# Reordering the last token tile's router steps on the Vector engine in `out_and_route`

A Trainium2 kernel in raw Bass, reviewed for correctness before it was run.

## The reference

~~~python
import jax, jax.numpy as jnp
from jax import lax
import numpy as np
D_MODEL = 1024
BATCH = 1
SEQ = 128
DEPTH = 2
DEC_BATCH = 1
DEC_SEQ = 512
PAST_LEN = 128
GRID_W = 64
N_EVEN = (DEPTH + 1) // 2
N_ODD = DEPTH // 2
HEAD_DIM = 64
NA_WIDTH = D_MODEL // 2
NA_HEADS = NA_WIDTH // HEAD_DIM
WIN_ROWS = 8
WIN_COLS = 16
FN_WIDTH = D_MODEL // 2
FN_GROUP_DIM = 64
FN_GROUPS = FN_WIDTH // FN_GROUP_DIM
SG_WIDTH = D_MODEL
SG_GROUPS = 4
SG_GROUP_DIM = SG_WIDTH // SG_GROUPS
CHUNK = 128
N_EXPERTS = 16
N_EXPERT_GROUPS = 4
EXPERTS_PER_GROUP = N_EXPERTS // N_EXPERT_GROUPS
TOP_K = 2
EXPERT_FF = D_MODEL // 4
EPS = 1e-6
NEG_INF = -1e30
kernel_name = "hybrid_natten_fnet_gmlp_moe_diffusion_step"
def rmsnorm(x, g):
    xf = x.astype(jnp.float32)
    y = xf * lax.rsqrt(jnp.mean(xf * xf, axis=-1, keepdims=True) + EPS)
    return (y * g.astype(jnp.float32)).astype(x.dtype)
def modulate(x, g, shift, scale):
    return rmsnorm(x, g) * (1 + scale) + shift
def ada_chunks(cond, w, b):
    m = jax.nn.silu(cond) @ w + b
    return jnp.split(m, 6, axis=-1)
def context_attention(q, k, v):
    s = jnp.einsum('bqhd,bkhd->bhqk', q, k).astype(jnp.float32) * (HEAD_DIM ** -0.5)
    p = jax.nn.softmax(s, axis=-1).astype(v.dtype)
    out = jnp.einsum('bhqk,bkhd->bqhd', p, v)
    return out.reshape(q.shape[0], q.shape[1], NA_WIDTH)
def neighbourhood_attention(q, k, v, k_ctx, v_ctx, rpb):
    B, L, H, Dh = q.shape
    rows = L // GRID_W
    wr = min(WIN_ROWS, rows)
    r = jnp.arange(rows)
    row_start = jnp.clip(r - wr // 2, 0, rows - wr)
    row_idx = row_start[:, None] + jnp.arange(wr)[None, :]
    col = jnp.arange(GRID_W)
    col_start = jnp.clip(col - WIN_COLS // 2, 0, GRID_W - WIN_COLS)
    col_valid = (col[None, :] >= col_start[:, None]) & (col[None, :] < col_start[:, None] + WIN_COLS)
    qg = q.reshape(B, rows, GRID_W, H, Dh)
    kg = k.reshape(B, rows, GRID_W, H, Dh)[:, row_idx]
    vg = v.reshape(B, rows, GRID_W, H, Dh)[:, row_idx]
    scale = HEAD_DIM ** -0.5
    s_lat = jnp.einsum('brqhd,brikhd->brhqik', qg, kg).astype(jnp.float32) * scale
    dr = row_idx - r[:, None] + (WIN_ROWS - 1)
    dc = jnp.clip(col[None, :] - col[:, None] + (WIN_COLS - 1), 0, 2 * WIN_COLS - 2)
    bias = rpb[:, dr[:, None, :, None], dc[None, :, None, :]]
    s_lat = s_lat + jnp.transpose(bias, (1, 0, 2, 3, 4)).astype(jnp.float32)[None]
    s_lat = jnp.where(col_valid[:, None, :], s_lat, NEG_INF).reshape(B, rows, H, GRID_W, wr * GRID_W)
    s_ctx = jnp.einsum('brqhd,bkhd->brhqk', qg, k_ctx).astype(jnp.float32) * scale
    p = jax.nn.softmax(jnp.concatenate([s_lat, s_ctx], axis=-1), axis=-1).astype(v.dtype)
    p_lat = p[..., :wr * GRID_W].reshape(B, rows, H, GRID_W, wr, GRID_W)
    p_ctx = p[..., wr * GRID_W:]
    out = (jnp.einsum('brhqik,brikhd->brqhd', p_lat, vg)
           + jnp.einsum('brhqk,bkhd->brqhd', p_ctx, v_ctx))
    return out.reshape(B, L, NA_WIDTH)
def fourier_mix(u):
    B, L, _ = u.shape
    uf = u.astype(jnp.float32).reshape(B, L, FN_GROUPS, FN_GROUP_DIM)
    y = jnp.fft.fft2(uf, axes=(1, 3), norm='ortho').real
    return y.reshape(B, L, FN_WIDTH).astype(u.dtype)
def spatial_gating(z, v_gain, w_s, b_s):
    B, L, _ = z.shape
    z = jax.nn.gelu(z)
    u, v = jnp.split(z, 2, axis=-1)
    v = rmsnorm(v.reshape(B, L, SG_GROUPS, SG_GROUP_DIM), v_gain.reshape(SG_GROUPS, SG_GROUP_DIM))
    vc = v.reshape(B, L // CHUNK, CHUNK, SG_GROUPS, SG_GROUP_DIM)
    s = jnp.einsum('gpq,bnqgd->bnpgd', w_s, vc) + b_s.T[:, :, None]
    return u * s.reshape(B, L, SG_WIDTH)
def moe(h, router_w, router_b, w_gate, w_up, w_down):
    B, L, D = h.shape
    t = h.reshape(B * L, D)
    scores = jax.nn.sigmoid((t @ router_w).astype(jnp.float32))
    sel = (scores + router_b.astype(jnp.float32)).reshape(-1, N_EXPERT_GROUPS, EXPERTS_PER_GROUP)
    group_score = lax.top_k(sel, TOP_K)[0].sum(-1)
    g_best = jnp.argmax(group_score, axis=-1)
    sel_in = jnp.take_along_axis(sel, g_best[:, None, None], axis=1)[:, 0]
    _, local = lax.top_k(sel_in, TOP_K)
    ids = g_best[:, None] * EXPERTS_PER_GROUP + local
    w = jnp.take_along_axis(scores, ids, axis=1)
    w = w / jnp.sum(w, axis=-1, keepdims=True)
    gates = jnp.sum(jax.nn.one_hot(ids, N_EXPERTS, dtype=jnp.float32) * w[..., None], axis=1).astype(h.dtype)
    hid = jax.nn.silu(jnp.einsum('nd,edf->nef', t, w_gate)) * jnp.einsum('nd,edf->nef', t, w_up)
    y = jnp.einsum('nef,efd->nd', hid * gates[:, :, None], w_down)
    return y.reshape(B, L, D)
def _trunk(x, cond, cache_k, cache_v, w):
    (ada_w, ada_b, norm1_g, norm2_g, na_w_in, na_w_out, q_gain, k_gain, rpb,
     sg_w_in, sg_w_out, sg_v_gain, sg_w_s, sg_b_s, router_w, router_b,
     moe_w_gate, moe_w_up, moe_w_down) = w
    is_context = cache_k is None
    ks, vs = [], []
    B, L, _ = x.shape
    for layer in range(DEPTH):
        sh1, sc1, g1, sh2, sc2, g2 = ada_chunks(cond, ada_w[layer], ada_b[layer])
        h = modulate(x, norm1_g[layer], sh1, sc1)
        if layer % 2 == 0:
            i = layer // 2
            proj = h @ na_w_in[i]
            q, k, v, u = jnp.split(proj, [NA_WIDTH, 2 * NA_WIDTH, 3 * NA_WIDTH], axis=-1)
            q = rmsnorm(q.reshape(B, L, NA_HEADS, HEAD_DIM), q_gain[i])
            k = rmsnorm(k.reshape(B, L, NA_HEADS, HEAD_DIM), k_gain[i])
            v = v.reshape(B, L, NA_HEADS, HEAD_DIM)
            if is_context:
                a = context_attention(q, k, v)
                ks.append(k)
                vs.append(v)
            else:
                a = neighbourhood_attention(q, k, v, cache_k[:, i], cache_v[:, i], rpb[i])
            mix = jnp.concatenate([a, fourier_mix(u)], axis=-1) @ na_w_out[i]
        else:
            j = layer // 2
            mix = spatial_gating(h @ sg_w_in[j], sg_v_gain[j], sg_w_s[j], sg_b_s[j]) @ sg_w_out[j]
        x = x + g1 * mix
        h = modulate(x, norm2_g[layer], sh2, sc2)
        x = x + g2 * moe(h, router_w, router_b, moe_w_gate[layer], moe_w_up[layer], moe_w_down[layer])
    return x, ks, vs
def setup_inputs(seed: int = 0) -> dict:
    key = jax.random.key(seed)
    ks = jax.random.split(key, 32)
    def nrm(k, shape, scale):
        return jax.random.normal(k, shape, jnp.float32) * scale
    D = D_MODEL
    return {
        "x_prompt": nrm(ks[0], (BATCH, SEQ, D), 1.0),
        "x_sample": nrm(ks[1], (DEC_BATCH, DEC_SEQ, D), 1.0),
        "cache_k": nrm(ks[2], (DEC_BATCH, N_EVEN, PAST_LEN, NA_HEADS, HEAD_DIM), 1.0),
        "cache_v": nrm(ks[3], (DEC_BATCH, N_EVEN, PAST_LEN, NA_HEADS, HEAD_DIM), 1.0),
        "c": nrm(ks[4], (DEC_BATCH, D), 1.0),
        "c_ctx": nrm(ks[5], (D,), 1.0),
        "ada_w": nrm(ks[6], (DEPTH, D, 6 * D), 0.5 * D ** -0.5),
        "ada_b": nrm(ks[7], (DEPTH, 6 * D), 0.02),
        "norm1_g": 1.0 + nrm(ks[8], (DEPTH, D), 0.1),
        "norm2_g": 1.0 + nrm(ks[9], (DEPTH, D), 0.1),
        "na_w_in": nrm(ks[10], (N_EVEN, D, 3 * NA_WIDTH + FN_WIDTH), D ** -0.5),
        "na_w_out": nrm(ks[11], (N_EVEN, NA_WIDTH + FN_WIDTH, D), (NA_WIDTH + FN_WIDTH) ** -0.5),
        "q_gain": 1.0 + nrm(ks[12], (N_EVEN, HEAD_DIM), 0.1),
        "k_gain": 1.0 + nrm(ks[13], (N_EVEN, HEAD_DIM), 0.1),
        "rpb": nrm(ks[14], (N_EVEN, NA_HEADS, 2 * WIN_ROWS - 1, 2 * WIN_COLS - 1), 0.1),
        "sg_w_in": nrm(ks[15], (N_ODD, D, 2 * SG_WIDTH), D ** -0.5),
        "sg_w_out": nrm(ks[16], (N_ODD, SG_WIDTH, D), SG_WIDTH ** -0.5),
        "sg_v_gain": 1.0 + nrm(ks[17], (N_ODD, SG_WIDTH), 0.1),
        "sg_w_s": nrm(ks[18], (N_ODD, SG_GROUPS, CHUNK, CHUNK), CHUNK ** -0.5),
        "sg_b_s": 1.0 + nrm(ks[19], (N_ODD, SG_GROUPS, CHUNK), 0.1),
        "router_w": nrm(ks[20], (D, N_EXPERTS), D ** -0.5),
        "router_b": nrm(ks[21], (N_EXPERTS,), 0.01),
        "moe_w_gate": nrm(ks[22], (DEPTH, N_EXPERTS, D, EXPERT_FF), D ** -0.5),
        "moe_w_up": nrm(ks[23], (DEPTH, N_EXPERTS, D, EXPERT_FF), D ** -0.5),
        "moe_w_down": nrm(ks[24], (DEPTH, N_EXPERTS, EXPERT_FF, D), EXPERT_FF ** -0.5),
    }
def reference(x_prompt, x_sample, cache_k, cache_v, c, c_ctx, ada_w, ada_b, norm1_g, norm2_g,
              na_w_in, na_w_out, q_gain, k_gain, rpb, sg_w_in, sg_w_out, sg_v_gain, sg_w_s, sg_b_s,
              router_w, router_b, moe_w_gate, moe_w_up, moe_w_down):
    w = (ada_w, ada_b, norm1_g, norm2_g, na_w_in, na_w_out, q_gain, k_gain, rpb,
         sg_w_in, sg_w_out, sg_v_gain, sg_w_s, sg_b_s, router_w, router_b,
         moe_w_gate, moe_w_up, moe_w_down)
    y_prompt, k_list, v_list = _trunk(x_prompt, c_ctx[None, None, :], None, None, w)
    k_ctx = jnp.stack(k_list, axis=1)
    v_ctx = jnp.stack(v_list, axis=1)
    y_sample, _, _ = _trunk(x_sample, c[:, None, :], cache_k, cache_v, w)
    return (y_prompt, y_sample, k_ctx, v_ctx)
_drawn_inputs = setup_inputs
def setup_inputs(seed=0):
    import zlib
    import numpy as np
    out = dict(_drawn_inputs(seed))
    spreads = {}
    factors = {'q_gain': 2.947, 'rpb': 7.827}
    for name, (base, spread) in spreads.items():
        noise = np.random.default_rng([zlib.crc32(name.encode()), seed]).standard_normal(out[name].shape)
        drawn = base * np.exp(spread * noise) if base else spread * noise
        out[name] = __import__('jax').numpy.asarray(drawn.astype(out[name].dtype))
    for name, factor in factors.items():
        out[name] = (out[name] * factor).astype(out[name].dtype)
    return out
~~~

## The kernel before

This version passed the check below.

Parts that the change does not touch are left out, as marked.

~~~python
from contextlib import ExitStack
import numpy as np
import concourse.bass as bass
from concourse import mybir
F32 = mybir.dt.float32
I32 = mybir.dt.int32
ALU = mybir.AluOpType
ACT = mybir.ActivationFunctionType
AX = mybir.AxisListType.X
P = 128
D = 1024
DC = D // P
GRID_W, GRID_R = 64, 8
TT = 5
TOK = TT * P
HEADS, HD = 8, 64
E, FF = 16, 256
SG = 4
EPS = 1e-6
NEG = -1e30
QUARTERS = [4, 5, 4, 3, 3, 2, 3, 5, 3, 2, 2, 6, 3, 3, 2, 2]
RANK_AT = [1, 3, 4, 5, 10, 6, 2, 7, 11, 12, 0, 8, 9, 13, 14]
QUARTER_AT = [sum(QUARTERS[:i]) for i in range(E)]
NPASS = sum(QUARTERS) // 4
RANKED = E - 1
MAXOV = 12
NTILE = NPASS + MAXOV
WSLOTS = 5
PLACES = 192
RING_BANKS = 5
ADA_N = 6 * D // 512
COLS_T = P // GRID_R
KEY_START = [0, 64, 192, 256]
BIAS_TYPE = [0, 1, 1, 2]
BAND = 256
W0 = [16, 8, 0]
UNITS = [(hp, 0, par) for hp in range(4) for par in range(2)]
UNITS += [(hp, qt, par) for hp in range(4) for qt in range(1, TT) for par in range(2)]
NCTX = HEADS
PAIRS = len(UNITS) // 2
PAIR_LAG = 2
P_BUFS, PT_BUFS = 6, 4
ADA_GROUPS = 3
ADA_AFTER = {(0, 1): [(0, 4), (0, 5)], (0, 2): [(0, 6)], (0, 3): [(0, 7), (0, 8)], (0, 4): [(0, 9), (0, 10)],
             (1, 0): [(0, 11)], (2, 0): [(1, 0)], (2, 2): [(1, 1)], (2, 3): [(1, 2)], (2, 4): [(1, 3)],
             (3, 0): [(1, 4)], (3, 1): [(1, 5), (1, 6)], (3, 2): [(1, 7)], (3, 3): [(1, 8)], (3, 4): [(1, 9)]}
ADA_FOURIER = {0: [(1, 10)], 1: [(1, 11)]}
IN_BZ, SPLIT = 4, 5
LOADS = [(("ada", 0, b), b) for b in range(4)]
# ... lines 50 to 55 left out
HALF = 512 // 2 + 1
RC_N = 281 + MAXOV + PLACES + NTILE + 4 * RANKED
TILE_STEPS = [("t", 0), ("p", 0), ("t", 1), ("t", 2), ("p", 1), ("t", 3), ("p", 2), ("t", 4), ("p", 3), ("p", 4)]
# ... lines 59 to 69 left out
TILES = plan_tiles()
FIRST_PASS = [QUARTER_AT[p] // 4 for p in range(E)]
LAST_PASS = [(QUARTER_AT[p] + QUARTERS[p] - 1) // 4 for p in range(E)]
# ... lines 73 to 82 left out
SLOT, FOLLOWS, OVERFLOW_AFTER = plan_slots()
FIRST_OVERFLOW = min(LAST_PASS[p] for p in OVERFLOW_AFTER)
# ... lines 85 to 149 left out
JOBS = plan_jobs()
JOB = {key: k for k, (key, _) in enumerate(JOBS)}
# ... lines 152 to 163 left out
JOB_BANK, SAME_BANK_BEFORE = plan_banks()
def build(nc, x_prompt, x_sample, cache_k, cache_v, c, c_ctx, ada_w, ada_b, norm1_g, norm2_g, na_w_in, na_w_out,
          q_gain, k_gain, rpb, sg_w_in, sg_w_out, sg_v_gain, sg_w_s, sg_b_s, router_w, router_b, moe_w_gate,
          moe_w_up, moe_w_down, dft, tables, mask, route_consts, y_prompt, y_sample, k_ctx, v_ctx):
    with ExitStack() as ctx:
        def sb(name, n):
            return ctx.enter_context(nc.sbuf_tensor(name, [P, n], F32))
        def sem(name):
            return ctx.enter_context(nc.semaphore(name))
        def dram(name, shape):
            return nc.dram_tensor(name, shape, F32, kind="Internal").ap()
        Xr, Hr, HTr = sb("x_res", TT * D), sb("h_tok", TT * D), sb("h_feat", DC * TOK)
        UV_N = 10240
        UV, RING, BZ, PS, SM = sb("uv", UV_N), sb("ring", 9 * 2048), sb("bz", 6144), sb("ps", 2560), sb("small", 472)
        X = Xr[:, :].rearrange("p (t d) -> p t d", t=TT)
        H = Hr[:, :].rearrange("p (t d) -> p t d", t=TT)
        HT = HTr[:, :].rearrange("p (c n) -> p c n", c=DC)
# ... lines 181 to 226 left out
        Z = UV[:, 0:4096].rearrange("p (h w) -> p h w", h=HEADS)
        mk = UV[:, 4096:4864].rearrange("p (y k r) -> p y k r", y=3, r=GRID_R)
        ZM = BZ[:, :].rearrange("p (h y k r) -> p h y k r", h=HEADS, y=3, r=GRID_R)
        junk = PS[:, 0:1024]
        V = UV[:, 0:2560].rearrange("p (t n) -> p t n", t=TT)
        U = UV[:, 2560:5120].rearrange("p (t n) -> p t n", t=TT)
        QT = UV[:, 5120:7680].rearrange("p (g n) -> p g n", g=4)
        KT = UV[:, 7680:10240].rearrange("p (g n) -> p g n", g=4)
# ... lines 235 to 258 left out
        XG = UV[:, 0:3072].rearrange("p (b n) -> p b n", b=3)
        XT = UV[:, 3072:6144].rearrange("p (b c n) -> p b c n", b=3, c=DC)
        YO = UV[:, 6144:9216].rearrange("p (b n) -> p b n", b=3)
# ... lines 262 to 306 left out
        bank = [ctx.enter_context(nc.psum_tensor(f"bank{i}", [P, 512], F32)) for i in range(8)]
# ... lines 308 to 362 left out
        OVN = ["gathered0", "gathered1", "gathered2", "in0", "in1", "in2", "xt_mm", "xt_act", "xt_dve", "gu_mm",
# ... lines 364 to 856 left out
            for v in range(PAIRS + PAIR_LAG):
                for par in range(2):
                    if v < PAIRS:
                        exponentials(2 * v + par)
                for par in range(2):
                    if v >= PAIR_LAG:
                        read_pt(2 * (v - PAIR_LAG) + par)
            out_and_route(0)
            act.wait_ge(y_zeroed, 16)
            experts(0)
            def norm_rows(t):
                act.wait_ge(x_out, t + 1)
                square_sum(2 * TT + t)
                act.wait_ge(rstd, 2 * TT + t + 1)
                nc.scalar.activation(H[:, t, :], X[:, t, :], ACT.Copy, scale=rs[:, t:t + 1]).then_inc(normed, 1)
            def gelu(b, t):
                key = ("p", 1, b, t)
                dst = V1 if b >= 2 else U1
                wait_job(act, key)
                nc.scalar.activation(dst[:, t, 512 * (b % 2):512 * (b % 2) + 512], jbank(key)[:, :],
                                     ACT.Gelu_apprx_tanh).then_inc(job_read_act, 1)
            scale_first(0, 0)
            scale_first(0, 1)
            norm_rows(0)
            scale_first(0, 2)
            read_tile(1, ("tt", 0, 0), 0)
            norm_rows(1)
            scale_first(0, 3)
            norm_rows(2)
            scale_first(0, 4)
            gelu(2, 0)
            read_tile(1, ("tt", 1, 0), 1)
            read_tile(1, ("tt", 2, 0), 2)
            norm_rows(3)
            gelu(2, 1)
            read_tile(1, ("tt", 3, 0), 3)
            norm_rows(4)
            gelu(2, 2)
            read_tile(1, ("tt", 4, 0), 4)
            gelu(2, 3)
            gelu(2, 4)
            act.wait_ge(sumsq, 3 * TT)
            act.dma_start(ws, sg_w_s[0].rearrange("g p q -> p g q")).then_inc(sg_in, 16)
            act.dma_start(vgain, sg_v_gain[0:1, :].to_broadcast([P, D])).then_inc(sg_in, 16)
            with nc.allow_non_contiguous_dma(reason="512 scalars, one per partition and group"):
                act.dma_start(bs, sg_b_s[0].rearrange("g p -> p g")).then_inc(sg_in, 16)
            for b in (3, 1, 0):
                for t in range(TT):
                    gelu(b, t)
            copy_job(("ws",), wst, jbank(("ws",))[:, :].rearrange("p (g n) -> p g n", g=SG))
            for t in range(TT):
                for h in range(2):
                    key = ("ut", t, h)
                    copy_job(key, HT[:, 4 * h:4 * h + 4, P * t:P * (t + 1)],
                             jbank(key)[:, :].rearrange("p (c n) -> p c n", c=4))
            out_and_route(1)
            experts(1)
            for t in range(TT):
                scale_first(1, t)
        @blk.vector
        def _(dve):
            steps = [0]
            def link(ins):
                steps[0] += 1
                ins.then_inc(dve_step, 1)
                dve.wait_ge(dve_step, steps[0])
            link(nc.vector.memset(nhalf, -0.5))
            for b in (5, 6):
                nc.vector.memset(bank[b][:, :], 0.0).then_inc(banks_zeroed, 1)
            def mean_square(k):
                t = k % TT
                dve.wait_ge(sumsq, k + 1)
                nc.vector.tensor_scalar(ms[:, t:t + 1], ss[:, t:t + 1], 1.0 / D, EPS, ALU.mult, ALU.add)\
                    .then_inc(meansq, 1)
            def finish_rows(layer, g):
                rows, gains = side_rows(layer, g)
                dve.wait_ge(side_in[layer][g], 32 if g == 1 else 64)
                dve.wait_ge(ada_mm, ADA_N * layer + 4 * g + 4)
                biased = nc.vector.tensor_tensor(rows, ada_bank(layer, g)[:, :], rows, ALU.add)
                if g == 1:
                    biased.then_inc(fin_done, 1)
                else:
                    link(biased)
                    scales = rows[:, 256:512] if g == 0 else rows[:, 0:256]
                    nc.vector.scalar_tensor_tensor(scales, scales, 1.0, gains, ALU.add, ALU.mult).then_inc(fin_done, 1)
            def set_mod1(layer):
                dve.wait_ge(modt_mm, 2 * layer + 1)
                for q in range(2):
                    nc.vector.tensor_copy(mod1[:, layer, q, :, :].rearrange("p k c -> p (k c)"),
                                          bank[7][:, :].rearrange("p (b r) -> p b r", r=32)[:, :, q]).then_inc(mod1_set, 1)
            for t in range(TT):
                mean_square(t)
            dve.wait_ge(small_in, 16 * 7)
            link(nc.vector.tensor_scalar(gcol[:, 0:1], gcol[:, 0:1], HD ** -0.5, None, ALU.mult))
            finish_rows(0, 0)
            set_mod1(0)
            def read_tile(layer, key, t):
                dve.wait_ge(mod1_set, 2 * (layer + 1))
                wait_job(dve, key)
                for c in range(4):
                    ins = nc.vector.tensor_scalar(HT[:, 4 + c, P * t:P * (t + 1)], jbank(key)[:, P * c:P * (c + 1)],
                                                  mod1[:, layer, cnd(t), 1, 4 + c:5 + c],
                                                  mod1[:, layer, cnd(t), 0, 4 + c:5 + c], ALU.mult, ALU.add)
                ins.then_inc(job_read_dve, 1)
            def read_transposes():
                read_tile(0, ("tc", 1), 0)
                for c in range(0, DC, 2):
                    key = ("t", c)
                    wait_job(dve, key)
                    nc.vector.tensor_scalar(latent_out(c), by_row(jbank(key)[:, :]), mod1[:, 0, 1, 1, c:c + 1],
                                            mod1[:, 0, 1, 0, c:c + 1], ALU.mult, ALU.add).then_inc(job_read_dve, 1)
            def red(out, in_, op=ALU.max):
                link(nc.vector.tensor_reduce(out, in_, AX, op))
            def bc(a, n):
                return a.unsqueeze(2).to_broadcast([P, a.shape[1], n])
            def row(a, n):
                return a.unsqueeze(1).to_broadcast([P, n, a.shape[1]])
            def tt(out, a, b, op):
                link(nc.vector.tensor_tensor(out, a, b, op))
            def set_mod2(layer):
                dve.wait_ge(modt_mm, 2 * layer + 2)
                nc.vector.tensor_copy(mod2[layer].rearrange("p k c q -> p (k c) q"),
                                      bank[7][:, :].rearrange("p (b r) -> p b r", r=32)[:, :, 0:2]).then_inc(mod2_set, 1)
            def out_and_route(layer):
                def add_half(t, b):
                    key = ("o", layer, t, b)
                    cols = slice(512 * b, 512 * b + 512)
                    dve.wait_ge(bcast_in, 96 * (layer + 1))
                    wait_job(dve, key)
                    nc.vector.tensor_tensor(tmp[b], jbank(key)[:, :], g_b[:, cnd(t), cols], ALU.mult)\
                        .then_inc(job_read_dve, 1)
                    wait_read(dve, key)
                    nc.vector.tensor_tensor(X[:, t, cols], X[:, t, cols], tmp[b], ALU.add).then_inc(x_mid, 1)
                    dve.wait_ge(x_mid, 2 * TT * layer + 2 * t + b + 1)
                def logits(t):
                    dve.wait_ge(logits_done, TT * layer + t + 1)
                    nc.vector.scalar_tensor_tensor(lgs[t % 2], logit_sum[:, t, :], rs[:, t:t + 1],
                                                   shifts[:, cnd(t), :], ALU.mult, ALU.add).then_inc(logits_ready, 1)
                def pick(t):
                    dve.wait_ge(scored, TT * layer + t + 1)
                    dve.wait_ge(rc_in, 16 * (layer + 1))
                    tt(sel, score[:, t, :], rb, ALU.add)
                    v = sel.rearrange("p (g j) -> p g j", j=4)
                    nc.vector.tensor_tensor(pairs[:, :, 0:3], v[:, :, 0:3], v[:, :, 1:4], ALU.add)
                    nc.vector.tensor_tensor(pairs[:, :, 3:5], v[:, :, 0:2], v[:, :, 2:4], ALU.add)
                    tt(pairs[:, :, 5:6], v[:, :, 0:1], v[:, :, 3:4], ALU.add)
                    red(gs, pairs)
                    red(one1, gs)
                    link(nc.vector.scalar_tensor_tensor(gtied, gs, one1, rank4, ALU.is_equal, ALU.mult))
                    red(one2, gtied)
                    link(nc.vector.tensor_scalar(goff, gtied, one2, -NEG, ALU.is_equal, ALU.mult))
                    link(nc.vector.scalar_tensor_tensor(v, bc(goff, 4), NEG, v, ALU.add, ALU.add))
                    for k in range(2):
                        picked_k = picks[:, t, k, :]
                        red(one1, sel)
                        link(nc.vector.scalar_tensor_tensor(picked_k, sel, one1, rank16, ALU.is_equal, ALU.mult))
                        red(one2, picked_k)
                        link(nc.vector.tensor_scalar(picked_k, picked_k, one2, None, ALU.is_equal))
                        if k == 0:
                            link(nc.vector.scalar_tensor_tensor(sel, picked_k, 2 * NEG, sel, ALU.mult, ALU.add))
                    nc.vector.tensor_tensor(both, picks[:, t, 0, :], picks[:, t, 1, :], ALU.add).then_inc(picked, 1)
                    if t >= 2:
                        dve.wait_ge(idx_mm, (TT + 1) * layer + t - 1)
                    link(nc.vector.tensor_scalar(tile_oh[t % 2][:, :, E:2 * E], picks[:, t, :, :], tokid[:, t:t + 1], None, ALU.mult))
                def place(t):
                    dve.wait_ge(pos_done, (TT + 1) * layer + t + 1)
                    tt(prod2, picks[:, t, :, :], row(pos[:, t, :], 2), ALU.mult)
                    red(pos2, prod2, ALU.add)
                    nc.vector.tensor_tensor(place_oh[t % 2], bc(pos2, PLACES), row(iota, 2), ALU.is_equal).then_inc(placed, 1)
                    if t < TT - 1:
                        tt(earlier, earlier, both, ALU.add)
                for q in range(2):
                    nc.vector.tensor_tensor(rw2[:, q, :, :], rw,
                                            mod2[layer][:, 1, :, q].unsqueeze(2).to_broadcast([P, DC, E]), ALU.mult)\
                        .then_inc(router_set, 1)
                dve.wait_ge(rc_in, 16 * (layer + 1))
                for out in tile_oh:
                    nc.vector.memset(out, 0.0)
                link(nc.vector.memset(earlier, 0.0))
                dve.wait_ge(shift_done, 2 * layer + 1)
                nc.vector.tensor_copy(shift_rows, shift_mm).then_inc(router_set, 1)
                for t in range(TT):
                    k = (2 * layer + 1) * TT + t
                    add_half(t, 0)
                    if t == 0:
                        dve.wait_ge(shift_done, 2 * layer + 2)
                        nc.vector.tensor_copy(shifts, shift_all.rearrange("p (q e) -> p q e", q=2))\
                            .then_inc(router_set, 1)
                        dve.wait_ge(router_set, 4 * (layer + 1))
                    if t:
                        logits(t - 1)
                        pick(t - 1)
                    add_half(t, 1)
                    key = ("r", layer, t, 1)
                    wait_job(dve, key)
                    nc.vector.tensor_copy(HT[:, 4:8, P * t:P * (t + 1)],
                                          jbank(key)[:, :].rearrange("p (c n) -> p c n", c=4)).then_inc(job_read_dve, 1)
                    if t:
                        place(t - 1)
                    mean_square(k)
                    dve.wait_ge(rstd, k + 1)
                    link(nc.vector.scalar_tensor_tensor(H[:, t, :], X[:, t, :], rs[:, t:t + 1], sc_b[:, cnd(t), :],
                                                        ALU.mult, ALU.mult))
                    if t == TT - 1:
                        logits(t)
                    nc.vector.tensor_tensor(H[:, t, :], H[:, t, :], sh_b[:, cnd(t), :], ALU.add).then_inc(h2_ready, 1)
                pick(TT - 1)
                place(TT - 1)
                dve.wait_ge(pos_done, (TT + 1) * (layer + 1))
                link(nc.vector.scalar_tensor_tensor(rank_key, cnt[:, 1:E], float(E), rank16[:, 1:E], ALU.mult, ALU.add))
                tt(rank_oh, row(rank_key, RANKED), bc(rank_key, RANKED), ALU.is_gt)
                red(rank_of, rank_oh, ALU.add)
                dve.wait_ge(idx_mm, (TT + 1) * layer + TT)
                nc.vector.tensor_copy(idx_i[:, 0:1], idx_low[:, 0:1]).then_inc(idx_ready, 1)
                tt(rank_oh, bc(rank_of, RANKED), row(ranks, RANKED), ALU.is_equal)
                oh_by_rank = rank_oh.rearrange("p e r -> p r e")
                tt(by_rank, oh_by_rank, row(expert_no, RANKED), ALU.mult)
                red(ids, by_rank, ALU.add)
                nc.vector.tensor_copy(ids_i, ids).then_inc(ids_ready, 1)
                tt(by_rank, oh_by_rank, row(idx_low[:, 1:E], RANKED), ALU.mult)
                red(tok_low, by_rank, ALU.add)
                high = slice(0, PLACES - P)
                link(nc.vector.tensor_tensor(by_rank[high], oh_by_rank[high],
                                             idx_high[:, 1:E].unsqueeze(1).to_broadcast([PLACES - P, RANKED, RANKED]),
                                             ALU.mult))
                nc.vector.tensor_reduce(tok_high[high], by_rank[high], AX, ALU.add).then_inc(ids_ready, 1)
                dve.wait_ge(idx_mm, (TT + 1) * (layer + 1))
                nc.vector.tensor_copy(idx_i[:, 1:NPASS], idx_pass[:, 1:NPASS]).then_inc(idx_ready, 1)
            def route_weights(layer):
                dve.wait_ge(h2_ready, TT * (layer + 1))
                for k in range(2):
                    tt(prod, picks[:, :, k, :], score, ALU.mult)
                    red(w12[:, k, :], prod, ALU.add)
                tt(wsum, w12[:, 0, :], w12[:, 1, :], ALU.add)
                link(nc.vector.reciprocal(wsum, wsum))
                tt(w12, w12, row(wsum, 2), ALU.mult)
                nc.vector.memset(one16, 1.0)
                nc.vector.memset(start[:, 0:1], 0.0)
                link(nc.vector.memset(cap[:, 0:1], 32.0 * QUARTERS[0]))
                for out, table in ((start, first_row), (cap, room)):
                    tt(by_rank, rank_oh, row(table, RANKED), ALU.mult)
                    red(out[:, 1:E], by_rank, ALU.add)
                tt(excess, cnt, cap, ALU.subtract)
                link(nc.vector.tensor_scalar(ovf, excess, 0.5, None, ALU.is_gt))
                for k in range(1, TT):
                    link(nc.vector.scalar_tensor_tensor(ovf, excess, k * P + 0.5, ovf, ALU.is_gt, ALU.add))
                link(nc.vector.tensor_tensor_scan(inc, one16, ovf, 0.0, ALU.mult, ALU.add))
                tt(le, row(inc, MAXOV), bc(oi, E), ALU.is_le)
                red(ovx[:, 1:1 + MAXOV], le, ALU.add)
                link(nc.vector.tensor_scalar(ovx[:, 1:1 + MAXOV], ovx[:, 1:1 + MAXOV], float(E - 1), None, ALU.min))
                link(nc.vector.tensor_copy(ovx[:, 0:1], inc[:, E - 1:E]))
                nc.vector.tensor_copy(over_i, ovx).then_inc(routed, 1)
            def route_slots(layer):
                tt(delta, inc, ovf, ALU.subtract)
                link(nc.vector.tensor_scalar(delta, delta, float(P), float(NPASS * P), ALU.mult, ALU.add))
                tt(delta, delta, cap, ALU.subtract)
                tt(delta, delta, start, ALU.subtract)
                tt(big, pos, row(cap, TT), ALU.is_ge)
                tt(big, big, row(delta, TT), ALU.mult)
                tt(rowno, pos, row(start, TT), ALU.add)
                tt(rowno, rowno, big, ALU.add)
                for k in range(2):
                    tt(prod, picks[:, :, k, :], rowno, ALU.mult)
                    red(sl[:, TT * k:TT * (k + 1)], prod, ALU.add)
                nc.vector.tensor_copy(slot_i, sl.rearrange("p (s t) -> p t s", s=2)).then_inc(slots_set, 1)
                tt(late_tiles, bc(sl, NTILE), row(tile_lo, 2 * TT), ALU.is_ge)
                red(hi, late_tiles, ALU.add)
                link(nc.vector.tensor_scalar(hi, hi, -1.0, None, ALU.add))
                link(nc.vector.scalar_tensor_tensor(lo, hi, -float(P), sl, ALU.mult, ALU.add))
                tt(late_place, bc(lo, P), row(iota[:, 0:P], 2 * TT), ALU.is_equal)
                link(nc.vector.tensor_scalar(hi, hi, float(P), None, ALU.mult))
                tt(late_oh, bc(hi, MAXOV), row(tile_lo[:, NPASS:NTILE], 2 * TT), ALU.is_equal)
                toks = tokid.unsqueeze(1).unsqueeze(3).to_broadcast([P, 2, TT, MAXOV])
                oh4 = late_oh.rearrange("p (s t) n -> p s t n", s=2)
                nc.vector.tensor_tensor(oh4, oh4, toks, ALU.mult).then_inc(late_onehot, 1)
            def experts(layer):
                base = NPASS * layer
                def read_xt(b, n):
                    dve.wait_ge(xt_mm, n)
                    nc.vector.tensor_copy(XT[:, b, 4:8, :], bank[1][:, :].rearrange("p (c n) -> p c n", c=4))\
                        .then_inc(xt_dve, 1)
                def read_y(e, b, round_):
                    if round_ is not None:
                        dve.wait_ge(y_stored[b], 16 * (rounds(b) * layer + round_))
                    dve.wait_ge(down_mm, base + e + 1)
                    nc.vector.tensor_copy(YO[:, b, 512:1024], bank[6][:, :]).then_inc(y_dve, 1)
                def body(e, b, round_, round_before):
                    dve.wait_ge(silu_done, base + e + 1)
                    nc.vector.tensor_tensor(hid, silu_g, bank[2][:, FF:2 * FF], ALU.mult).then_inc(hid_done, 1)
                    if e == 0:
                        read_xt(1, base + 2)
                        route_slots(layer)
                    if e == 3:
                        dve.wait_ge(late_idx_mm, layer + 1)
                        nc.vector.tensor_copy(idx_i[:, NPASS:NTILE], late_idx_sum).then_inc(late_idx_ready, 1)
                    if 0 < e < NPASS - 1:
                        read_xt((b + 1) % 3, base + e + 2)
                    if e > 0:
                        read_y(e - 1, (b - 1) % 3, round_before if e > 3 else None)
                read_xt(0, base + 1)
                route_weights(layer)
                expert_steps(dve, body)
                read_y(NPASS - 1, (NPASS - 1) % 3, (NPASS - 1) // 3)
                o_ = ov[layer]
                dve.sem_inc(o_["y_dve"], 1)
                n_over = dve.value_load(over_i[0:1, 0:1], min_val=0, max_val=MAXOV)
                def read_xt_over(n, s):
                    dve.wait_ge(o_["xt_mm"], n)
                    nc.vector.tensor_copy(XT[:, s, 4:8, :], bank[1][:, :].rearrange("p (c n) -> p c n", c=4))\
                        .then_inc(o_["xt_dve"], 1)
                with dve.If(n_over > 0):
                    read_xt_over(1, 1)
                with dve.Fori(0, MAXOV // 3) as g:
                    for u in range(3):
                        o, s = 3 * g + u, (u + 1) % 3
                        with dve.If(n_over > o):
                            dve.wait_ge(o_["silu"], o + 1)
                            nc.vector.tensor_tensor(hid, silu_g, bank[2][:, FF:2 * FF], ALU.mult)\
                                .then_inc(o_["hid"], 1)
                            with dve.If(n_over > o + 1):
                                read_xt_over(o + 2, (s + 1) % 3)
                            dve.wait_ge(y_stored[s], 16 * rounds(s) * (layer + 1))
                            dve.wait_ge(o_[f"stored{s}"], g + 1)
                            dve.wait_ge(o_["down_mm"], o + 1)
                            nc.vector.tensor_copy(YO[:, s, 512:1024], bank[6][:, :]).then_inc(o_["y_dve"], 1)
            def combine(layer, t):
                dve.wait_ge(bcast_g_in, 32 * (layer + 1))
                y1, y2 = picked_rows(t)[:, 0, :], picked_rows(t)[:, 1, :]
                dve.wait_ge(g_scaled, TT * layer + t + 1)
                link(nc.vector.scalar_tensor_tensor(y1, y2, w12[:, 1, t:t + 1], y1, ALU.mult, ALU.add))
                scaled = nc.vector.tensor_tensor(y2, y1, g_b[:, cnd(t), :], ALU.mult)
                link(scaled)
                nc.vector.tensor_tensor(X[:, t, :], X[:, t, :], y2, ALU.add).then_inc(x_out, 1)
            read_transposes()
            for b in range(2):
                for t in range(TT):
                    n = TT * b + t
                    if n == 5:
                        finish_rows(0, 1)
                    if n == 7:
                        finish_rows(0, 2)
                    if n == 8:
                        dve.wait_ge(z_in, 32)
                        dve.wait_ge(ada_mm, ADA_N)
                        for y in range(3):
                            ins = nc.vector.tensor_tensor(
                                ZM[:, :, y, :, :],
                                bass.AP(tensor=UV, offset=64 * (GRID_R - 1) + 47 - W0[y],
                                        ap=[[UV_N, P], [512, HEADS], [-1, 32], [-64, GRID_R]]),
                                mk[:, y, :, :].unsqueeze(1).to_broadcast([P, HEADS, 32, GRID_R]), ALU.add)
                        ins.then_inc(zm_done, 1)
                    dve.wait_ge(qk_ss, n + 1)
                    nc.vector.tensor_reduce(ssq[:, t, 8 * b:8 * b + 8], sq[n % 2].rearrange("p (h d) -> p h d", d=HD),
                                            AX, ALU.add).then_inc(qk_summed, 1)
            dve.wait_ge(qk_summed, 2 * TT)
            nc.vector.tensor_scalar(msq, ssq.rearrange("p t h -> p (t h)"), 1.0 / HD, EPS, ALU.mult, ALU.add)\
                .then_inc(qk_ms, 1)
            dve.wait_ge(qk_rs, 1)
            for t in range(TT):
                wait_read(dve, ("p", 0, 1, t))
                hq = H[:, t, :].rearrange("p (h d) -> p h d", d=HD)
                r = rsq.rearrange("p (t h) -> p t h", t=TT)[:, t, :].unsqueeze(2).to_broadcast([P, 2 * HEADS, HD])
                nc.vector.tensor_tensor(hq, hq, r, ALU.mult).then_inc(qk_normed, 1)
            dve.wait_ge(qk_normed, TT)
            nc.vector.tensor_tensor(kout.rearrange("p (h d) -> p h d", d=HD),
                                    H[:, 0, 512:1024].rearrange("p (h d) -> p h d", d=HD),
                                    kgain_b.unsqueeze(1).to_broadcast([P, HEADS, HD]), ALU.mult).then_inc(qk_normed, 1)
            def copy_job(key, out, in_=None):
                wait_job(dve, key)
                nc.vector.tensor_copy(out, jbank(key)[:, :] if in_ is None else in_).then_inc(job_read_dve, 1)
            set_mod2(0)
            finish_rows(1, 0)
            for t in range(TT):
                copy_job(("p", 0, 3, t), U[:, t, :])
                if t == 0:
                    set_mod1(1)
                if t == 3:
                    finish_rows(1, 1)
            for g in (1, 2):
                wait_mod(dve, 0, g)
            copy_job(("fcb",), fab[0][:, 1, :])
            for m in range(4):
                if m:
                    wait_job(dve, ("fy", m - 2) if m >= 2 else ("fcy",))
                sums, out = jbank(("fb", m)), fab[(m + 1) % 2][:, 1, :]
                wait_job(dve, ("fb", m))
                nc.vector.tensor_copy(out[:, 0:HALF], sums[:, 0:HALF])
                nc.vector.tensor_scalar(out[:, HALF:512], sums[:, HALF - 2:0:-1], -1.0, None, ALU.mult)\
                    .then_inc(job_read_dve, 1)
                if m == 1:
                    finish_rows(1, 2)
            wait_read(dve, ("t", DC - 1))
            set_mod2(1)
            dve.wait_ge(kv_out, 32)
            wait_job(dve, ("fb", 3))
            nc.vector.memset(zeros, 0.0).then_inc(qk_normed, 1)
            wait_job(dve, ("kct",))
            key = ("qtc",)
            wait_job(dve, key)
            nc.vector.tensor_scalar(QT[:, :, 0:P], jbank(key)[:, :].rearrange("p (g n) -> p g n", g=4), gcol[:, 0:1],
                                    None, ALU.mult).then_inc(job_read_dve, 1)
            for hp in range(4):
                key = ("qt", hp)
                wait_job(dve, key)
                nc.vector.tensor_scalar(QT[:, hp, P:TOK], jbank(key)[:, :], gcol[:, 0:1], None, ALU.mult)\
                    .then_inc(job_read_dve, 1)
            def normalise(u):
# ... lines 1264 to 1333 left out
        def _(pe):
# ... lines 1335 to 1376 left out
            def out_projection(layer):
# ... lines 1378 to 1387 left out
                def router_transposes(t, h):
                    pe.wait_ge(x_mid, 2 * TT * layer + 2 * t + h + 1)
                    transposes(("r", layer, t, h), [X[:, t, P * (4 * h + i):P * (4 * h + i + 1)] for i in range(4)])
                def logits(t, h):
                    wait_read(pe, ("r", layer, t, h))
                    pe.wait_ge(router_set, 4 * (layer + 1))
# ... lines 1394 to 1421 left out
                for t in range(TT):
# ... lines 1423 to 1433 left out
                    if t:
                        logits(t - 1, 0)
                        logits(t - 1, 1)
                    if t >= 2:
                        indices(t - 2)
# ... lines 1439 to 1441 left out
                router_transposes(TT - 1, 0)
                logits(TT - 1, 0)
                router_transposes(TT - 1, 1)
                logits(TT - 1, 1)
                indices(TT - 2)
                positions(TT - 1)
# ... lines 1448 to 1465 left out
            ALL = [(0, 4, 0, 0)]
# ... lines 1467 to 1761 left out
_INS = ["x_prompt", "x_sample", "cache_k", "cache_v", "c", "c_ctx", "ada_w", "ada_b", "norm1_g", "norm2_g", "na_w_in",
        "na_w_out", "q_gain", "k_gain", "rpb", "sg_w_in", "sg_w_out", "sg_v_gain", "sg_w_s", "sg_b_s", "router_w",
        "router_b", "moe_w_gate", "moe_w_up", "moe_w_down"]
_OUTS = [(1, P, D), (1, 512, D), (1, 1, P, HEADS, HD), (1, 1, P, HEADS, HD)]
def kernel(**inputs):
# ... lines 1767 to 1775 left out
    for name, a in given.items():
        arrays[f"in_{name}"] = a
        args.append(nc.dram_tensor(f"in_{name}", a.shape, F32, kind="ExternalInput").ap())
    for i, shape in enumerate(_OUTS):
        args.append(nc.dram_tensor(f"out_{i}", shape, F32, kind="ExternalOutput").ap())
# ... lines 1781 to 1784 left out
~~~

## The change

The last of the five token tiles has no following tile to hide its router chain behind. The change issues `logits(t)` for that tile earlier and runs `pick(t)` between the two Vector instructions that build `H[:, t, :]`. The ScalarE sigmoid can then overlap with the row scaling, and the expert choice reaches the TensorEngine sooner, so `place(TT - 1)` and the ranking can start earlier.

~~~diff
--- before.py
+++ after.py
@@ -1053,15 +1053,16 @@
                                           jbank(key)[:, :].rearrange("p (c n) -> p c n", c=4)).then_inc(job_read_dve, 1)
                     if t:
                         place(t - 1)
                     mean_square(k)
+                    if t == TT - 1:
+                        logits(t)
                     dve.wait_ge(rstd, k + 1)
                     link(nc.vector.scalar_tensor_tensor(H[:, t, :], X[:, t, :], rs[:, t:t + 1], sc_b[:, cnd(t), :],
                                                         ALU.mult, ALU.mult))
                     if t == TT - 1:
-                        logits(t)
+                        pick(t)
                     nc.vector.tensor_tensor(H[:, t, :], H[:, t, :], sh_b[:, cnd(t), :], ALU.add).then_inc(h2_ready, 1)
-                pick(TT - 1)
                 place(TT - 1)
                 dve.wait_ge(pos_done, (TT + 1) * (layer + 1))
                 link(nc.vector.scalar_tensor_tensor(rank_key, cnt[:, 1:E], float(E), rank16[:, 1:E], ALU.mult, ALU.add))
                 tt(rank_oh, row(rank_key, RANKED), bc(rank_key, RANKED), ALU.is_gt)
~~~

## The check

The check is the build for the chip, then a run in the instruction-level simulator with its race detector on. The run must end, and the outputs must be finite and agree with the reference within bounds. The ways it can end:

A. it passes
B. a data race: two accesses to the same memory (SBUF, PSUM or DRAM) that nothing orders, a PSUM bank conflict among them
C. a semaphore race: a wait that different increments can meet, or an increment or clear that is not ordered with a wait and can change what the wait sees
D. deadlock or hang: instructions wait on each other for ever, whether the build finds the cycle, the simulator stops, or the run times out
E. NaN or inf turns up in an output or on the way
F. wrong values: finite, but they differ from the reference by more than the check allows
G. a read of memory that was never written or still holds another tile's data, or an access out of bounds
H. the build refuses the kernel: no space, an operand or instruction that the hardware rules do not allow, or a check of the builder such as low-precision accumulation
I. the chip stops the program with an error

## The review, before the run

The change touches only Vector program order, for `t == TT - 1`, in both layers. The moved `logits(t)` now sits at a point where different waits have already been passed. The question is which of those waits it needed.

**`rs[:, t:t + 1]` (least trusted).** `logits(t)` reads three operands: `logit_sum[:, t, :]`, `rs[:, t:t + 1]` and `shifts[:, cnd(t), :]`.
- Its only wait is `dve.wait_ge(logits_done, TT * layer + t + 1)`, which covers the TensorEngine sums.
- `rs` is not written by any visible Vector code. Vector writes `ms` in `mean_square(k)` and increments `meansq`. Another engine turns that into `rs` and raises `rstd`. It is probably GpSimd, given the `nhalf` exponent of -0.5; ScalarE in `norm_rows` also has to wait on `rstd`.
- With k = (2·layer + 1)·5 + 4, k is 9 in layer 0 and 19 in layer 1. The needed waits are `rstd` ≥ 10 and `rstd` ≥ 20.
- Before the change, `dve.wait_ge(rstd, k + 1)` stood ahead of `logits(t)`. Now it stands after.
- At the new place, the highest `rstd` value Vector has waited for is 9 (or 19), from tile 3. That covers column 3, not column 4.

**Can another chain order that read?**
- `logits_done` comes from the TensorEngine. The visible head of its `logits(t, h)` waits on the router-transpose copies and `router_set`.
- `router_transposes` waits on `x_mid`. The half-1 copy is made by Vector before `mean_square(k)`.
- These products use unnormalised X, with the row scale applied afterwards, so the TensorEngine has no need of `rstd`. Nothing shown carries the new `rs` write back to Vector.
- Program order does not help either. The `rs` write can begin only after `mean_square(k)` completes, and the read is issued right behind it.

**The other tiles.** `logits(t - 1)` for tiles 0 to 3 runs one trip later, after `rstd` was awaited for that tile. Only the last tile is exposed.

**Consequence.** The write and the read of `rs[:, 4:5]` are unordered. Column 4 is reused (`t = k % TT`), so an early read finds the previous norm's finite value, not NaN. The logits of 128 tokens would then be scaled by the wrong row factor. The logit sums may be ready while `place(3)` runs, so an early read is plausible. The detector should object whichever access lands first.

**Checked and found safe:**
- `lgs[t % 2]`: `logits(4)` overwrites slot 0 from tile 2. `pick(2)` already waited for `scored` of tile 2.
- `pick(4)` waits `scored` ≥ 5·layer + 5. `logits(4)` has already incremented `logits_ready`, so the producer is not behind the waiter.
- `idx_mm` in `pick(4)`: it needs 6·layer + 3. The TensorEngine runs `indices(2)` in trip 4, ahead of the last tile's logits, so no cycle appears.
- `both`, `earlier` and `picks`: `place(3)` has waited for `pos_done` of tile 3 and updated `earlier` before `pick(4)` overwrites `both`.
- `H[:, 4, :]`: the scaling is still linked and comes after the `rstd` wait. The shift add follows `pick(4)` and still raises `h2_ready` once.
- `h2_ready` is now delayed behind `scored`. That would deadlock only if the sigmoid's engine waited for the last `h2_ready` first. That part is not shown, but nothing in the dataflow asks for it.
- Counts: `logits_ready`, `picked`, `placed`, `meansq` and `h2_ready` keep the same number of increments per layer. `link` counts in issue order, so `dve_step` stays consistent.
- Shapes, dtypes and PSUM banks do not change. `logit_sum` is still guarded by `logits_done`.

A: 5%, B: 86%, C: 1%, D: 3%, E: 0.5%, F: 3%, G: 0.5%, H: 0.5%, I: 0.5%.

Forecast: B

## The result

The version failed with a data race.

~~~text
RaceCondition: Single-core race (core 0)
WRITE(small) without proper synchronization with prior op READ(small) which is DVE instruction #340, but this WRITE is only synchronized with DVE instructions through #339.
Prior Instruction I-3952 : DVE TensorScalarPtr wait:S[logits_done]>=5 out=[dt.float32@uv_set+6400:[[10240, 128], [1, 16]]] in=[dt.float32@bank5_set+64:[[512, 128], [1, 16]], dt.float32@small_set+334:[[472, 128], [1, 1]], dt.float32@uv_set+3488:[[10240, 128], [1, 16]]] op0=AluOpType.mult reverse0=False op1=AluOpType.add reverse1=False apply_transpose=False is_tensor_scalar_addr=False is_scalar_tensor_tensor=True is_tensor_tensor_scan=False negate_second_output=False  update:S[logits_ready]++1
Current Instruction I-1743 :  PL TensorTensor wait:S[meansq]>=10 out=[dt.float32@small_set+334:[[472, 128], [1, 1]]] in=[dt.float32@small_set+329:[[472, 128], [1, 1]], dt.float32@small_set+335:[[472, 128], [1, 1]]] op=AluOpType.pow  update:S[rstd]++1
~~~

## The repair

A later version passed the same check. Against the failing version:

~~~diff
--- before.py
+++ after.py
@@ -1048,21 +1048,21 @@
                         pick(t - 1)
                     add_half(t, 1)
                     key = ("r", layer, t, 1)
                     wait_job(dve, key)
                     nc.vector.tensor_copy(HT[:, 4:8, P * t:P * (t + 1)],
                                           jbank(key)[:, :].rearrange("p (c n) -> p c n", c=4)).then_inc(job_read_dve, 1)
                     if t:
                         place(t - 1)
                     mean_square(k)
+                    dve.wait_ge(rstd, k + 1)
                     if t == TT - 1:
                         logits(t)
-                    dve.wait_ge(rstd, k + 1)
                     link(nc.vector.scalar_tensor_tensor(H[:, t, :], X[:, t, :], rs[:, t:t + 1], sc_b[:, cnd(t), :],
                                                         ALU.mult, ALU.mult))
                     if t == TT - 1:
                         pick(t)
                     nc.vector.tensor_tensor(H[:, t, :], H[:, t, :], sh_b[:, cnd(t), :], ALU.add).then_inc(h2_ready, 1)
                 place(TT - 1)
                 dve.wait_ge(pos_done, (TT + 1) * (layer + 1))
                 link(nc.vector.scalar_tensor_tensor(rank_key, cnt[:, 1:E], float(E), rank16[:, 1:E], ALU.mult, ALU.add))
                 tt(rank_oh, row(rank_key, RANKED), bc(rank_key, RANKED), ALU.is_gt)
~~~

## Why

The fault is the place of `logits(t)` against `dve.wait_ge(rstd, k + 1)` for the last tile. `logits(t)` multiplies `logit_sum[:, t, :]` by `rs[:, t:t + 1]`, and its only wait is `dve.wait_ge(logits_done, TT * layer + t + 1)`. The column `rs[:, t:t + 1]` is produced on another engine. Vector writes `ms` in `mean_square(k)` and raises `meansq`; the other engine raises it to a power, writes `rs` and raises `rstd`.

In the version before, the `rstd` wait and the row scaling both stood ahead of `logits(t)`. The change put `logits(t)` between `mean_square(k)` and the wait.

The message gives the numbers:
- The prior read waits for `S[logits_done]>=5`. That is TT·0 + 4 + 1, so layer 0, t = 4.
- It reads `bank5_set+64`, which is 4·16: the fifth block of 16 logit sums.
- It reads `small_set+334`, width 1. The current write, a `PL TensorTensor` with `op=AluOpType.pow`, has `out` at the same `small_set+334`.
- That write waits for `S[meansq]>=10`. With k = (2·0 + 1)·5 + 4 = 9, the tenth increment is the one from `mean_square(9)`. The write then does `S[rstd]++1`.

The write is therefore ordered after Vector work up to `mean_square(9)`. The message puts that limit at #339, and the read is #340. In code order `logits(4)` is the next Vector compute instruction after `mean_square(9)`, which fits; naming #339 as `mean_square(9)` is an inference from that order. No semaphore runs from the read to the write, and the wait that would have run from the write to the read comes after the read.

The detector named the read as the prior operation. In that order the logits take the column left by k = 4, the previous use with `t = k % TT`. Layer 1 has the same gap at k = 19, with the column left by k = 14; the message does not reach that far.

The repair moves one line: `dve.wait_ge(rstd, k + 1)` now precedes `logits(t)`. Vector cannot issue the read until `rstd` reaches 10 in layer 0, or 20 in layer 1, and the write raises that count when it completes. The write is thus ordered before the read, and the logits use the new row factor. This cures the data flow; it does not merely quiet the detector. The row scaling stays behind the same wait.

The repaired version keeps `pick(t)` between the scaling and the shift add, and keeps `logits(t)` ahead of the scaling. It passed, so neither of those moves is at fault, nor is the later `h2_ready`.

How far the outputs would have moved is not settled, because the run stopped at the race (not run).

## On a chip

Yes, it can do harm: the architecture overview in the Trainium skill says that engines run separate instruction streams ordered only by semaphores, and the code has none between this read and this write. If the sums are ready early, Vector could scale the last tile's router logits by an older norm's factor, giving finite but wrong scores and possibly other experts, with nothing in the code to flag it. How often the read would win on a chip is not run.

## The review in hindsight

The review named the fault, its letter and the column. The deciding step was to list the operands of the moved `logits(t)`, ask which engine writes each, and find that "Its only wait is `dve.wait_ge(logits_done, TT * layer + t + 1)`".

It then worked the count: `rstd` ≥ 10 is needed in layer 0, and the highest value Vector had awaited was 9, from tile 3. The message's `S[meansq]>=10` and `S[logits_done]>=5` fit that trip. Its guess that GpSimd writes `rs` is confirmed by the `PL` instruction with `pow`.

It also looked for a second path through the TensorEngine before concluding, and noted that earlier tiles are covered because their logits run one trip later. Its closing of `pick(4)` against deadlock held, since the repaired version keeps that move and passed. No real flaw shows.

## What to carry to other kernels

When an instruction is moved earlier, list every operand it reads and find the wait that covered each one at the old place; a wait written for a neighbouring instruction may have been covering it too. A function's own wait may guard only one of its inputs, as `logits_done` guards the sums here but not the row factor. Compare the semaphore value the moved read needs with the highest value already awaited on that engine at the new place. A last-trip special case deserves its own count, since the other trips may be covered by an earlier iteration.
